# A change to a kernel

A Trainium2 kernel in raw Bass. Each change is traced through the code before it is run; then its result is given, and at the end why.

## The inputs

From the reference program:

~~~python
D_MODEL = 1024
BATCH = 1
SEQ = 128
DEPTH = 2
DEC_BATCH = 1
DEC_SEQ = 512
PAST_LEN = 128
GRID_W = 64
D_A = D_MODEL
FOURIER_GROUPS = 4
FOURIER_GROUP_DIM = D_A // FOURIER_GROUPS
D_B = D_MODEL
CONV_K = 3
FC_IN = 2 * D_A + 4 * D_B
SSD_EXPAND = 2
SSD_D_INNER = SSD_EXPAND * D_MODEL
SSD_HEAD_DIM = 64
SSD_HEADS = SSD_D_INNER // SSD_HEAD_DIM
SSD_GROUPS = 8
SSD_D_STATE = 128
SSD_CONV_DIM = SSD_D_INNER + 2 * SSD_GROUPS * SSD_D_STATE
SSD_IN = SSD_D_INNER + SSD_CONV_DIM + 2 * SSD_HEADS
CHUNK = 128
EPS = 1e-6
kernel_name = "hybrid_fourier_shortconv_ssd_diffusion_step"
_drawn_inputs = setup_inputs
def setup_inputs(seed: int = 0) -> dict:
    key = jax.random.key(seed)
    ks = jax.random.split(key, 24)
    nrm = lambda k, shape, s: jax.random.normal(k, shape, jnp.float32) * s
    ne = (DEPTH + 1) // 2
    no = DEPTH // 2
    dt0 = jnp.exp(jax.random.uniform(ks[14], (no, 2, SSD_HEADS), jnp.float32,
                                     minval=math.log(1e-3), maxval=math.log(1e-1)))
    return {
        "x_prompt": nrm(ks[0], (BATCH, SEQ, D_MODEL), 1.0),
        "x_sample": nrm(ks[1], (DEC_BATCH, DEC_SEQ, D_MODEL), 1.0),
        "state_ssm": nrm(ks[2], (DEC_BATCH, no, 2, SSD_HEADS, SSD_HEAD_DIM, SSD_D_STATE), 0.3),
        "c": nrm(ks[3], (DEC_BATCH, D_MODEL), 1.0),
        "c_ctx": nrm(ks[4], (D_MODEL,), 1.0),
        "w_mod": nrm(ks[5], (DEPTH, D_MODEL, 3 * D_MODEL), D_MODEL ** -0.5),
        "b_mod": nrm(ks[6], (DEPTH, 3 * D_MODEL), 0.02),
        "norm_g": 1.0 + nrm(ks[7], (DEPTH, D_MODEL), 0.02),
        "fc_w_in": nrm(ks[8], (ne, D_MODEL, FC_IN), D_MODEL ** -0.5),
        "fc_conv_w": nrm(ks[9], (ne, CONV_K, D_B), CONV_K ** -0.5),
        "fc_w_out": nrm(ks[10], (ne, D_A + D_B, D_MODEL), (D_A + D_B) ** -0.5),
        "ssd_w_in": nrm(ks[11], (no, D_MODEL, SSD_IN), D_MODEL ** -0.5),
        "ssd_conv_w": nrm(ks[12], (no, CONV_K, SSD_CONV_DIM), CONV_K ** -0.5),
        "ssd_conv_b": nrm(ks[13], (no, SSD_CONV_DIM), 0.02),
        "ssd_dt_bias": dt0 + jnp.log(-jnp.expm1(-dt0)),
        "ssd_a_log": jnp.log(jax.random.uniform(ks[15], (no, 2, SSD_HEADS), jnp.float32, minval=1.0, maxval=16.0)),
        "ssd_d": 1.0 + nrm(ks[16], (no, SSD_HEADS), 0.1),
        "ssd_norm_g": 1.0 + nrm(ks[17], (no, SSD_D_INNER), 0.02),
        "ssd_w_out": nrm(ks[18], (no, SSD_D_INNER, D_MODEL), SSD_D_INNER ** -0.5),
        "final_norm_g": 1.0 + nrm(ks[19], (D_MODEL,), 0.02),
    }
def setup_inputs(seed=0):
    import zlib
    import numpy as np
    out = dict(_drawn_inputs(seed))
    spreads = {}
    factors = {'ssd_d': 4.353, 'ssd_norm_g': 6.856, 'final_norm_g': 2.801}
    for name, (base, spread) in spreads.items():
        noise = np.random.default_rng([zlib.crc32(name.encode()), seed]).standard_normal(out[name].shape)
        drawn = base * np.exp(spread * noise) if base else spread * noise
        out[name] = jnp.asarray(drawn.astype(out[name].dtype))
    for name, factor in factors.items():
        out[name] = (out[name] * factor).astype(out[name].dtype)
    return out
~~~

## The kernel

This version passes the check below. Parts that the changes do not touch are left out, as marked.

~~~python
from contextlib import ExitStack
import concourse.bass as bass
from concourse import mybir
F32 = mybir.dt.float32
F32R = mybir.dt.float32r
ALU = mybir.AluOpType
ACT = mybir.ActivationFunctionType
P = 128
D = 1024
KT = D // P
LAT, CTX = 512, 128
TOK = LAT + CTX
# ... lines 13 to 23 left out
G = 8
# ... lines 25 to 30 left out
class Chain:
    def __init__(self, eng, sem, base=0):
        self.eng, self.sem, self.base, self.n = eng, sem, base, 0
    def tick(self, ins):
        self.n += 1
        ins.then_inc(self.sem, 1)
    def sync(self):
        self.eng.wait_ge(self.sem, self.base + self.n)
def build_step(nc, A, outs):
    y_prompt, y_sample, new_state = outs
    mod_scr = nc.dram_tensor("mod_scr", (4, 2, D), F32, kind="Internal").ap()
    x1_scr = nc.dram_tensor("x1_scr", (P, NT * D), F32, kind="Internal").ap()
    l_scr = nc.dram_tensor("l_scr", (64, TOK), F32, kind="Internal").ap()
# ... lines 44 to 46 left out
    wm_src = [A["w_mod"][l].rearrange("(p t) n -> p t n", t=KT) for l in range(2)]
    wout_src = [A[n][0].rearrange("(k p) n -> p k n", p=P) for n in ("fc_w_out", "ssd_w_out")]
    ctx = ExitStack()
    with ctx:
        def sb(name, shape, dt=F32):
            return ctx.enter_context(nc.sbuf_tensor(name, shape, dt))
        def sem(name):
            return ctx.enter_context(nc.semaphore(name))
        PS = ctx.enter_context(nc.psum_tensor("PS", [P, 8, 512], F32))
# ... lines 56 to 59 left out
        h_hi = sb("h_hi", [P, KT, TOK], F32R)
        h_lo = sb("h_lo", [P, KT, TOK], F32R)
# ... lines 62 to 65 left out
        group_sum = cst[:, 3 * P:3 * P + 2]
        ones = sb("ones", [P, P])
        cond = sb("cond", [P, 2, KT])
        par1 = sb("par1", [P, P])
        par2 = sb("par2", [P, 72])
        ss_mod = sb("ss_mod", [P, 2, 2, KT])
# ... lines 72 to 77 left out
        def carve(off, *dims):
            n = 1
            for d in dims:
                n *= d
            assert off + n <= NBIG, (off, dims)
            v = big[:, off:off + n]
            if len(dims) == 2:
                return v.rearrange("p (a b) -> p a b", a=dims[0])
            if len(dims) == 3:
                return v.rearrange("p (a b c) -> p a b c", a=dims[0], b=dims[1])
            if len(dims) == 4:
                return v.rearrange("p (a b c d) -> p a b c d", a=dims[0], b=dims[1], c=dims[2])
            return v
        x = carve(0, NT, D)
        yT = carve(5120, 16, TOK)
# ... lines 93 to 99 stand in the diff
        mod_sb = carve(25220, 2, 512)
        praw = carve(21504 + 2048, 2, P)
        praw3 = carve(23808, P)
# ... lines 103 to 116 left out
        bias_rows = carve(20480, D)
        xn1 = carve(5120, 2, D)
        xT1 = carve(5120 + 2048, KT, TOK)
        gtmp = carve(25100, 2, 512)
        fin_g = carve(17408, D)
        sq_junk = carve(15360, 2, D)
        dtw_raw = carve(24000, KT, 64)
# ... lines 124 to 154 left out
        GT = take(G, GTW)
        CPG = take(G, 16)
# ... lines 157 to 164 left out
        d_in = carve(12400 + 4416, HEADS)
        landed = [sem(f"landed{i}") for i in range(RING)]
        hi_ready, lo_ready, unit_used = sem("hi_ready"), sem("lo_ready"), sem("unit_used")
# ... lines 168 to 174 stand in the diff
        cond_ready, ones_ready, par_T, par_ready = sem("cond_ready"), sem("ones_ready"), sem("par_T"), sem("par_ready")
        sq_done, ms_done, rstd_done, xn_done = sem("sq_done"), sem("ms_done"), sem("rstd_done"), sem("xn_done")
        xt_ready, xt_done, v_done, hh_done, h_ready = sem("xt_ready"), sem("xt_done"), sem("v_done"), sem("hh_done"), sem("h_ready")
        h_odd_ready = sem("h_odd_ready")
        xtb_done = sem("xtb_done")
        fdone, ub_ready, gd_ready, q_ready, ab_act, ab_dve = sem("fdone"), sem("ub_ready"), sem("gd_ready"), sem("q_ready"), sem("ab_act"), sem("ab_dve")
        ld_ready, ya_done, dft_landed = sem("ld_ready"), sem("ya_done"), sem("dft_landed")
        conv_step, yb_done = sem("conv_step"), sem("yb_done")
        modw_landed, acc_step, red_ready, row_copied, row_stored, bias_landed = (
            sem("modw_landed"), sem("acc_step"), sem("red_ready"), sem("row_copied"), sem("row_stored"), sem("bias_landed"))
        bias_zeroed = sem("bias_zeroed")
        x_back, gate_landed = sem("x_back"), sem("gate_landed")
        yh_done, yl_done, y_even_used = sem("yh_done"), sem("yl_done"), sem("y_even_used")
        out_ready, out_evac, x_updated = sem("out_ready"), sem("out_evac"), sem("x_updated")
        p3_landed, stored = sem("p3_landed"), sem("stored")
        mod_step = sem("mod_step")
        exponent_ready = sem("exponent_ready")
        w_done, w_full = sem("w_done"), sem("w_full")
        cpg_ready, cp0_ready, dt_rows = sem("cpg_ready"), sem("cp0_ready"), sem("dt_rows")
        (dtw_landed, tot_copied, bc_landed, dtw_hi, dtw_lo, dtp_ready, cum_ready, lt_ready, tab_dve, tab_act, tables_ready) = (sem(n) for n in (
            "dtw_landed", "tot_copied", "bc_landed", "dtw_hi", "dtw_lo", "dtp_ready", "cum_ready", "lt_ready", "tab_dve", "tab_act", "tables_ready"))
        (proj_free, z_ready, zth_done, cen_done, tap_step, th_done, conv_done, grp_done) = (sem(n) for n in (
            "proj_free", "z_ready", "zth_done", "cen_done", "tap_step", "th_done", "conv_done", "grp_done"))
        (tr_ready, tok_done, h0_landed, h_T, hs0_done, cb_ready, cbm_done, xw_done, st_ready, st_done, hd_done) = (sem(n) for n in (
            "tr_ready", "tok_done", "h0_landed", "h_T", "hs0_done", "cb_ready", "cbm_done", "xw_done", "st_ready", "st_done", "hd_done"))
        (sc_ready, sc_done, small_stored, m_done, exp_done, g_done, y_ready, t_done, pool_step, u_done, a_step, gz_done) = (sem(n) for n in (
            "sc_ready", "sc_done", "small_stored", "m_done", "exp_done", "g_done", "y_ready", "t_done", "pool_step", "u_done", "a_step", "gz_done"))
        (sqy_done, msy_done, ry_done, yn_done, ytr_ready, yt_done, fg_landed, fin_done) = (sem(n) for n in (
            "sqy_done", "msy_done", "ry_done", "yn_done", "ytr_ready", "yt_done", "fg_landed", "fin_done"))
        y_stored = [sem(f"y_stored{i}") for i in range(2)]
        lfb_landed = [sem(f"lfb_landed{i}") for i in range(2)]
        block = ctx.enter_context(nc.Block())
        def split_hi(act, u, slot):
            act.wait_ge(landed[slot], 16 * (u // RING + 1) if isinstance(u, int) else u[1])
            un = u if isinstance(u, int) else u[0]
            if not isinstance(u, int) or u >= RING:
                act.wait_ge(unit_used, un - (RING - 1))
            act.activation(w_hi[:, slot, :], raw_w[:, slot, :], ACT.Copy).then_inc(hi_ready, 1)
        def split_lo(dve, u, slot):
            un = u if isinstance(u, int) else u[0]
            dve.wait_ge(hi_ready, un + 1)
            dve.tensor_tensor(w_lo[:, slot, :], raw_w[:, slot, :], w_hi[:, slot, :].bitcast(F32),
                              ALU.subtract).then_inc(lo_ready, 1)
# ... lines 218 to 226 left out
        def h_wait(eng, layer, kt):
            eng.wait_ge(h_odd_ready if kt % 2 else h_ready, KT // 2 * layer + kt // 2 + 1)
        def channel_tile(pe, slot, pair):
            for kt in range(KT):
                ws = slice(kt * P, (kt + 1) * P)
                for n, (w, h) in enumerate(((w_hi, h_hi), (w_hi, h_lo), (w_lo, h_hi))):
                    for s in range(2):
                        mm = pe.matmul(PS[:, 2 * pair + s, 0:HALF], w[:, slot, ws], h[:, kt, s * HALF:(s + 1) * HALF],
                                       start=(kt == 0 and n == 0), stop=(kt == KT - 1 and n == 2))
            mm.then_inc(unit_used, 1)
        def norm_act(act):
            junk = carve(20480, D)
            for t in range(NT + 2):
                if t < NT:
                    act.wait_ge(x_landed[t], 16)
                    if t:
                        act.wait_ge(sq_done, t)
                    act.activation(junk, x[:, t, :], ACT.Square, accum_out=ssq[:, t:t + 1]).then_inc(sq_done, 1)
                if t >= 2:
                    act.wait_ge(xt_ready, t - 1)
                    b = 2 * (t % 2)
                    act.activation(xT0[:, :, (t - 2) * P:(t - 1) * P],
                                   PS[:, b:b + 2, :].rearrange("p b (k n) -> p (b k) n", n=P),
                                   ACT.Copy).then_inc(xt_done, 1)
        def norm_pool(pool, layer):
            for t in range(NT):
                n = NT * layer + t
                pool.wait_ge(sq_done, n + 1)
                pool.tensor_scalar(rstd[:, n:n + 1], ssq[:, n:n + 1], 1.0 / D, EPS, ALU.mult, ALU.add).then_inc(ms_done, 1)
                pool.wait_ge(ms_done, n + 1)
                pool.tensor_tensor(rstd[:, n:n + 1], rstd[:, n:n + 1], half_neg[:, :], ALU.pow).then_inc(rstd_done, 1)
        def norm_dve_tile(dve, layer, xnb, t):
            n = NT * layer + t
            dve.wait_ge(rstd_done, n + 1)
            if t >= 2:
                dve.wait_ge(xt_ready, n - 1)
            dve.tensor_scalar(xnb[:, t % 2, :], x[:, t, :], rstd[:, n:n + 1], None, ALU.mult).then_inc(xn_done, 1)
        def norm_pe_tile(pe, t):
            pe.wait_ge(xn_done, t + 1)
            if t >= 2:
                pe.wait_ge(xt_done, t - 1)
            b = 2 * (t % 2)
            for k in range(KT):
# ... lines 270 to 295 stand in the diff
                pool.tensor_tensor(h_lo[:, k, :], xT0[:, k, :], h_hi[:, k, :].bitcast(F32), ALU.subtract).then_inc(h_odd_ready, 1)
        def h_act(act, k):
            act.wait_ge(v_done, 2 * (k + 1))
            act.activation(h_hi[:, k, :], xT0[:, k, :], ACT.Copy).then_inc(hh_done, 1)
# ... lines 300 to 316 left out
        def out_split_dst(layer, q):
            if q in RING_STEPS[layer]:
                return y_hi[:, q % 2, :], y_lo[:, q % 2, :]
            return h_hi[:, q - 8, :], h_lo[:, q - 8, :]
# ... lines 321 to 332 left out
        def y_split_act(act, layer, q):
# ... lines 334 to 338 left out
            act.activation(out_split_dst(layer, q)[0], out_src(layer, q), ACT.Copy).then_inc(yh_done, 1)
        def y_split_dve(dve, layer, q):
            dve.wait_ge(yh_done, SPLIT_BASE[layer] + SPLITS[layer].index(q) + 1)
            hi, lo = out_split_dst(layer, q)
            dve.tensor_tensor(lo, out_src(layer, q), hi.bitcast(F32), ALU.subtract).then_inc(yl_done, 1)
# ... lines 344 to 354 left out
        def residual(dve, layer, hh, t):
# ... lines 356 to 366 left out
            dve.tensor_tensor(gtmp[:, t % 2, :], PS[:, (5 * hh + t) % 8, :], gate[:, int(t == NT - 1), 512 * hh:512 * hh + 512],
                              ALU.mult).then_inc(out_evac, 1)
            dve.wait_ge(out_evac, 10 * layer + 5 * hh + t + 1)
            xs = x[:, t, 512 * hh:512 * hh + 512]
            dve.tensor_tensor(xs, xs, gtmp[:, t % 2, :], ALU.add).then_inc(x_updated, 1)
# ... lines 372 to 398 left out
        def out_pe(pe, layer):
            u0 = (OUT0, OUT1)[layer]
            steps = list(range(24)) if layer == 0 else list(range(16)) + list(range(24, 32))
            for q in steps:
                hh, kt = q // 16, q % 16
                first, last = ((0, 15), (0, 15) if layer == 0 else (8, 7))[hh]
                if layer == 0 and q == 20:
                    pe.wait_ge(p3_landed, 16)
                    pe.wait_ge(out_evac, 4)
                    pe.transpose(PS[:, 3, 0:32], praw3[0:32, :], ident[0:32, 0:32]).then_inc(mod_T, 1)
# ... lines 409 to 453 left out
        def tile_square_act(act, t):
            junk = carve(17408, D)
# ... lines 456 to 458 left out
        def tile_mod_act(act, t):
# ... lines 460 to 462 left out
            for k in range(4):
                e = act.activation(xT1[:, k, t * P:(t + 1) * P], PS[:, TPAIR[t], k * P:(k + 1) * P], ACT.Identity,
                                   bias=ss_mod[:, 0, c, k:k + 1], scale=ss_mod[:, 1, c, k:k + 1])
            e.then_inc(xt_done, 1)
        def tile_hi_act(act, t):
            act.wait_ge(xt_done, NT + t + 1)
            act.wait_ge(xtb_done, t + 1)
            act.activation(h_hi[:, :, t * P:(t + 1) * P], xT1[:, :, t * P:(t + 1) * P], ACT.Copy).then_inc(hh_done, 1)
        def tile_mod_dve(dve, t):
# ... lines 472 to 474 left out
            for k in range(4, KT):
                e = dve.tensor_scalar(xT1[:, k, t * P:(t + 1) * P], PS[:, TPAIR[t] + 1, (k - 4) * P:(k - 3) * P],
                                      ss_mod[:, 1, c, k:k + 1], ss_mod[:, 0, c, k:k + 1], ALU.mult, ALU.add)
            e.then_inc(xtb_done, 1)
        def tile_lo(eng, t, k0, done):
            eng.wait_ge(hh_done, KT + t + 1)
            ks, ts = slice(k0, k0 + 4), slice(t * P, (t + 1) * P)
            eng.tensor_tensor(h_lo[:, ks, ts], xT1[:, ks, ts], h_hi[:, ks, ts].bitcast(F32), ALU.subtract).then_inc(done, 1)
        def tile_wait(pe, t):
            pe.wait_ge(h_ready, KT // 2 + t + 1)
            pe.wait_ge(h_odd_ready, KT // 2 + t + 1)
        def tail_act(act):
# ... lines 487 to 496 left out
            out_next_unit(act, split_hi, OUT0 + 12)
            tile_mod_act(act, 3)
            out_next_unit(act, split_hi, OUT0 + 13)
            tile_square_act(act, 4)
            tile_hi_act(act, 3)
            tile_mod_act(act, 4)
            tile_hi_act(act, 4)
            out_next_unit(act, split_hi, OUT0 + 14)
            out_next_unit(act, split_hi, OUT0 + 15)
        def tail_dve(dve):
            dve.wait_ge(mod_T, 5)
            dve.tensor_copy(ss_mod[:, 0], PS[:, 3, 0:16].rearrange("p (c j) -> p c j", c=2)).then_inc(mod_ready, 1)
            dve.scalar_tensor_tensor(out=ss_mod[:, 1], in0=PS[:, 3, 16:32].rearrange("p (c j) -> p c j", c=2), scalar=1.0,
                                     in1=par2[:, 8:16].unsqueeze(1).to_broadcast([P, 2, KT]), op0=ALU.add, op1=ALU.mult).then_inc(mod_ready, 1)
            residual(dve, 0, 1, 0)
            norm_dve_tile(dve, 1, xn1, 0)
            residual(dve, 0, 1, 1)
            tile_mod_dve(dve, 0)
            norm_dve_tile(dve, 1, xn1, 1)
            tile_lo(dve, 0, 0, h_ready)
            residual(dve, 0, 1, 2)
            tile_mod_dve(dve, 1)
            norm_dve_tile(dve, 1, xn1, 2)
            tile_lo(dve, 1, 0, h_ready)
            residual(dve, 0, 1, 3)
            tile_mod_dve(dve, 2)
            norm_dve_tile(dve, 1, xn1, 3)
            tile_lo(dve, 2, 0, h_ready)
            out_next_unit(dve, split_lo, OUT0 + 12)
            residual(dve, 0, 1, 4)
            tile_mod_dve(dve, 3)
            out_next_unit(dve, split_lo, OUT0 + 13)
            norm_dve_tile(dve, 1, xn1, 4)
            tile_lo(dve, 3, 0, h_ready)
            conv_params_dve(dve)
            tile_mod_dve(dve, 4)
            tile_lo(dve, 4, 0, h_ready)
            out_next_unit(dve, split_lo, OUT0 + 14)
            out_next_unit(dve, split_lo, OUT0 + 15)
        def tail_pool(pool):
            for t in range(NT):
                n = NT + t
                pool.wait_ge(sq_done, n + 1)
                pool.tensor_scalar(rstd[:, n:n + 1], ssq[:, n:n + 1], 1.0 / D, EPS, ALU.mult, ALU.add).then_inc(ms_done, 1)
# ... lines 541 to 545 left out
        def early_sp(sp, j):
            if j == 4:
# ... lines 548 to 552 left out
                sp.wait_ge(cb_ready, 2 * G)
                sp.wait_ge(tr_ready, 5 * G)
                sp.wait_ge(conv_done, 4 * G)
# ... lines 556 to 562 left out
            sp.dma_start(h_lo[:, 2 * j:2 * j + 2, :].bitcast(F32), y_scr[:, 2 * j:2 * j + 2, :]).then_inc(y_back[j], 16)
        def early_act(act, k):
            act.wait_ge(y_back[k // 2], 16)
            act.activation(h_hi[:, k, :], h_lo[:, k, :].bitcast(F32), ACT.Copy).then_inc(eh_done, 1)
        def early_dve(dve, k):
            dve.wait_ge(eh_done, k + 1)
            dve.tensor_tensor(h_lo[:, k, :], h_lo[:, k, :].bitcast(F32), h_hi[:, k, :].bitcast(F32), ALU.subtract).then_inc(el_done, 1)
        def early_pe(pe, k):
            if k == 0:
                pe.wait_ge(proj_free, 9 * G)
            if k % 2 == 0:
                pe.wait_ge(lo_ready, OUT1 + k // 2 + 1)
            pe.wait_ge(el_done, k + 1)
            for t in range(4):
                out_tile(pe, 1, k, t)
        y_back = [sem(f"y_back{i}") for i in range(8)]
# ... lines 579 to 610 stand in the diff
                for n, (w, h) in enumerate(((w_hi, h_hi), (w_hi, h_lo), (w_lo, h_hi))):
# ... lines 612 to 618 stand in the diff
            for t in range(3):
                norm_pe_tile(pe, t)
            pe.wait_ge(par_landed, 16 * PAR_DMAS)
            pe.transpose(PS[:, 6, 0:P], praw[:, 0, :], ident)
            pe.transpose(PS[:, 6, P:P + 72], praw[0:72, 1, :], ident[0:72, 0:72]).then_inc(par_T, 1)
            for t in range(3, NT):
                norm_pe_tile(pe, t)
            pe.wait_ge(cond_padded, 1)
# ... lines 627 to 640 stand in the diff
                pe.wait_ge(act_freed, 4 * i + k - 1)
                channel_tile(pe, k, k % 2)
            pe.wait_ge(ub_ready, 2 * i + 2)
# ... lines 644 to 648 left out
            for b, src in enumerate((2, 3, 0, 1, None)):
                if b == 4:
                    pe.wait_ge(q_ready, i + 1)
                for kt in range(2):
                    lhs = ut[:, kt, LAT:TOK] if src is None else ub[:, kt, src * P:(src + 1) * P]
# ... lines 654 to 665 left out
        def fourier_act(act, i, first):
            for k in range(4):
                act.wait_ge(unit_used, 4 * i + k + 1)
                src = pair_view(2 if first and k == 2 else k % 2)
                if k < 2:
                    if not first:
                        act.wait_ge(gd_ready, 5 * i)
                    act.activation(halves(ut[:, k, :]), src, ACT.Copy).then_inc(act_freed, 1)
                else:
                    if not first:
                        act.wait_ge(ya_done, 2 * i)
                    act.activation(halves(sz_a[:, k - 2, :]), src, ACT.Silu).then_inc(act_freed, 1)
                split_hi(act, unit(RING, i, 4, k), k)
# ... lines 679 to 681 left out
            act.activation(d02_sb, PS[:, 4, 0:2 * HG], ACT.Copy).then_inc(q_ready, 1)
            if not first:
                act.wait_ge(ld_ready, 2 * i)
            for b, r in ((2, 0), (3, 2), (4, 4)):
                act.wait_ge(gd_ready, 5 * i + b + 1)
                both = PS[:, 4 + b % 4, 0:2 * HG].rearrange("p (c m) -> p c m", c=2)
                act.activation(ab[:, r, 0:2, :], both[:, :, 0:P], ACT.Copy)
                act.activation(ab[:, r, 2:4, :], both[:, :, P:0:-1], ACT.Copy).then_inc(ab_act, 1)
        def fourier_dve(dve, i, first):
            ch = Chain(dve, fdone, 4 * i)
            for k in range(4):
                if k < 2:
# ... lines 694 to 703 left out
                    dve.tensor_tensor(ub[:, k, 0:P], e01[:, k, 0:P], e01[:, k, P:256], ALU.add).then_inc(ub_ready, 1)
# ... lines 705 to 722 left out
            for kt in range(2):
# ... lines 724 to 729 left out
                dve.tensor_tensor(yt[:, 0, LAT:TOK], PS[:, (6, 4)[kt], 0:P], sz_a[:, kt, LAT:TOK], ALU.mult).then_inc(ya_done, 1)
# ... lines 731 to 754 left out
        def mod_pool(pool):
# ... lines 756 to 764 left out
            for n in range(16):
                chunk, tp = n // 4, n % 4
                if n == 0:
                    pool.wait_ge(h_ready, KT // 2)
                    pool.wait_ge(h_odd_ready, KT // 2)
                else:
                    pool.wait_ge(acc_step, 4 * n)
                src = wm_src[0][:, :, 2048:3072] if chunk == 0 else wm_src[1][:, :, 1024 * (chunk - 1):1024 * chunk]
                pool.dma_start(mod_w, src[:, 2 * tp:2 * tp + 2, :]).then_inc(modw_landed, 16)
# ... lines 774 to 791 left out
        def conv_act(act, i, first, last):
            for p in range(8):
                act.wait_ge(unit_used, C0 + 8 * i + p + 1)
                src = pair_view(p % 2)
                j = p % 2
                if p < 2:
# ... lines 798 to 801 left out
                    act.activation(halves(cv_c[:, j, :]), src, ACT.Copy).then_inc(act_freed, 1)
                if p == 3:
# ... lines 804 to 806 left out
                    act.activation(mod_row, PS[:, 4, :], ACT.Copy).then_inc(row_copied, 1)
                if p >= 6:
                    if not first:
                        act.wait_ge(yb_done, 2 * i)
                    act.activation(halves(sz_b[:, j, :]), src, ACT.Silu).then_inc(act_freed, 1)
                split_hi(act, unit(C0 + RING, i, 8, p), p % 4)
        def conv_dve(dve, i, first, last):
            ch = Chain(dve, conv_step, CONV_DVE * i)
            for p in range(8):
                j = p % 2
                src = pair_view(p % 2)
# ... lines 818 to 868 left out
        def lfb_load(sp, g, c, slot):
            src = l_scr.rearrange("(g r) t -> g r t", r=8)[bass.ds(g, 1), :, c * P:(c + 1) * P]
# ... lines 871 to 888 left out
        def dt_weights_act(act):
            act.wait_ge(unit_used, OUT0 + 12)
            act.wait_ge(dtw_landed, 16)
            src = dtw_raw.rearrange("p k (d g h) -> p k d g h", d=2, g=G)
# ... lines 893 to 900 left out
        def conv_params_dve(dve):
# ... lines 902 to 904 left out
            for i in range(4):
                src = p1[:, :, i:16:2] if i < 2 else p1[:, :, 16 + 8 * (i - 2):24 + 8 * (i - 2)]
# ... lines 907 to 1104 left out
        class Body:
            def __init__(self, i, par, ssd=True, proj=True):
                self.i, self.par, self.ssd, self.proj = i, par, ssd, proj
                self.g = 2 * i + par
                self.n = self.g + 1
                self.np = (par + 1) % 2
                self.static = isinstance(i, int)
            def steps(self, engine):
                for step in PROLOGUE if not self.ssd else BODY[engine] if self.proj else LAST[engine]:
                    name = step.rstrip("0123456789")
                    yield name, [int(d) for d in step[len(name):]]
            def unit(self, k):
                return 12 * self.i + (IN1 + 6 * (self.par + 1) + k), (6 * (self.par + 1) + k) % RING
            def split_unit(self, k):
                c = IN1 + 6 * (self.par + 1) + k + 4
                if self.static:
                    return c + 12 * self.i
                return (12 * self.i + c, 48 * self.i + 16 * (c // RING + 1))
            def count2(self, c):
                m = 5 * self.par + c
                return 5 * self.i + m // 2, m % 2
        def ssd_pe(pe, B):
            g, n = B.g, B.n
            b0 = 5 * g
            for ev, a in B.steps("PE"):
# ... lines 1130 to 1149 left out
                elif ev == "Z":
                    t, half = a
# ... lines 1152 to 1226 left out
        def ssd_act(act, B):
# ... lines 1228 to 1235 left out
            for ev, a in B.steps("ACT"):
# ... lines 1237 to 1244 left out
                src = pair_view(pair)
# ... lines 1246 to 1301 left out
        def ssd_dve(dve, B):
# ... lines 1303 to 1311 left out
            for ev, a in B.steps("DVE"):
# ... lines 1313 to 1321 left out
                if ev == "tap":
                    cpn = cp[:, B.np, :]
                    cv_ = cvx[:, k, :] if k < 3 else cvC[:, B.np, :]
                    src = pair_view(pair)
# ... lines 1326 to 1338 left out
                elif ev == "sz":
# ... lines 1340 to 1343 left out
                    dve.scalar_tensor_tensor(out=sz[:, k, :], in0=zth[:, k % 2, :], scalar=1.0, in1=zs,
                                             op0=ALU.add, op1=ALU.mult).then_inc(proj_free, 1)
# ... lines 1346 to 1356 left out
                elif ev == "cbm":
                    dve.wait_ge(cb_ready, 2 * g + k + 1)
                    m, src = (4, PS[:, 7, :].rearrange("p (c l) -> p c l", c=4)) if k == 0 else (1, PS[:, 5, 0:P].unsqueeze(1))
# ... lines 1360 to 1362 left out
                elif ev == "G":
# ... lines 1364 to 1372 left out
                    dve.tensor_tensor(gm[:, r, :, :], ea[:, r, :, :], wt[:, r, :, :], ALU.mult).then_inc(g_done, 1)
                elif ev == "hup":
                    dve.wait_ge(st_ready, 3 * g + k + 1)
                    dve.wait_ge(hd_done, 3 * g + k + 1)
                    dve.tensor_tensor(hs[:, k + 1, :], PS[:, (4, 5, 4)[k], :], hd, ALU.add).then_inc(st_done, 1)
                elif ev == "yt":
# ... lines 1379 to 1381 left out
                    dve.tensor_tensor(yo.rearrange("p (h q) -> p h q", h=8), PS[:, (6, 4)[k % 2], :].rearrange("p (h q) -> p h q", h=8),
                                      heads(EL, 8, k), ALU.mult).then_inc(t_done, 1)
                elif ev == "ya":
# ... lines 1385 to 1388 left out
                    dve.tensor_tensor(aa[:, r, :], PS[:, (7, 5)[k % 2], 0:256], uu[:, r, :], ALU.add).then_inc(a_step, 1)
                    dve.wait_ge(a_step, b0 + k + 1)
                    dve.tensor_tensor(aa[:, r, :], aa[:, r, :], sz[:, k, :], ALU.mult).then_inc(gz_done, 1)
        def ssd_pool(pool, B):
# ... lines 1393 to 1405 left out
            for ev, a in B.steps("Pool"):
# ... lines 1407 to 1414 left out
                elif ev == "W":
# ... lines 1416 to 1418 left out
                    pool.tensor_tensor(wt[:, r, :, :], cbm[:, 1, k, :].unsqueeze(1).to_broadcast([P, 4, P]),
                                       table(tab, DTO + 4, 4)[:, k, :].unsqueeze(2).to_broadcast([P, 4, P]), ALU.mult).then_inc(w_done, 1)
# ... lines 1421 to 1427 left out
                elif ev == "u":
# ... lines 1429 to 1435 left out
                    else:
# ... lines 1437 to 1439 left out
                        pool.tensor_tensor(uu[:, r, :], uu[:, r, :], yo[:, 0:256], ALU.add).then_inc(u_done, 1)
                elif ev == "rs":
                    pool.wait_ge(sqy_done, b0 + k + 1)
                    pool.tensor_tensor(ry[:, r:r + 1], ssy[:, r:r + 1], eps_col[:, :], ALU.add).then_inc(msy_done, 1)
# ... lines 1444 to 1451 left out
        def ssd_sp(sp, B):
            g, n = B.g, B.n
            b0 = 5 * g
            for ev, a in B.steps("SP"):
# ... lines 1456 to 1462 left out
                if ev == "ld":
                    u, slot = B.unit(k)
                    sp.wait_ge(lo_ready, u + 3)
                    if B.static and n + 1 >= G:
# ... lines 1467 to 1469 left out
                elif ev == "lfb":
                    if B.static and g == G - 1 and k >= 3:
# ... lines 1472 to 1475 left out
                elif ev == "nst":
# ... lines 1477 to 1479 left out
                    if not (B.static and g + 1 == G):
# ... lines 1481 to 1487 left out
        def all_groups(eng, part):
            part(eng, Body(-1, 1, ssd=False))
            with eng.Fori(0, 3) as i:
                part(eng, Body(i, 0))
                part(eng, Body(i, 1))
            part(eng, Body(3, 0))
            part(eng, Body(3, 1, proj=False))
        PAR_DMAS = 6
        def fc_col(u):
            if u < 16:
                i, k = u // 4, u % 4
                return (0, 0, D, D)[k] + P * (2 * i + k % 2)
            i, p = (u - 16) // 8, (u - 16) % 8
            return (3 * D, 4 * D, 2 * D, 5 * D)[p // 2] + P * (2 * i + p % 2)
# ... lines 1502 to 1507 left out
        def _(sp):
# ... lines 1509 to 1512 left out
            sp.dma_start(praw[96:128, 0, :], A["ssd_conv_b"].rearrange("a (t n) -> (a t) n", n=P)).then_inc(par_landed, 16)
            sp.dma_start(praw[0:16, 1, :], A["norm_g"].rearrange("a (t n) -> (a t) n", n=P)).then_inc(par_landed, 16)
            sp.dma_start(praw[16:40, 1, :], A["fc_conv_w"].rearrange("a k (t n) -> (a k t) n", n=P)).then_inc(par_landed, 16)
# ... lines 1516 to 1536 stand in the diff
                for k in range(4):
                    sp.wait_ge(lo_ready, 4 * i + k + 1)
                    sp.dma_start(raw_w[:, k, :], fc_src[:, :, fc_col(4 * i + 4 + k):fc_col(4 * i + 4 + k) + P]).then_inc(landed[k], 16)
            for k in range(4):
                sp.wait_ge(lo_ready, 12 + k + 1)
                sp.dma_start(raw_w[:, k, :], fc_src[:, :, fc_col(16 + k):fc_col(16 + k) + P]).then_inc(landed[k], 16)
            for i in range(4):
                for p in range(8):
                    u = C0 + 8 * i + p + 4
                    sp.wait_ge(lo_ready, u - 3)
                    if u < OUT0:
                        src = fc_src[:, :, fc_col(u):fc_col(u) + P]
                        sp.dma_start(raw_w[:, u % 4, :], src).then_inc(landed[u % 4], 16)
# ... lines 1550 to 1570 left out
            sp.dma_start(x1_scr[:, 0:4 * D], x[:, 0:4, :].rearrange("p t d -> p (t d)")).then_inc(y_stored[0], 16)
            sp.dma_start(x1_scr[:, 4 * D:5 * D], x[:, 4, :]).then_inc(y_stored[1], 16)
# ... lines 1573 to 1575 left out
            all_groups(sp, ssd_sp)
            sp.wait_ge(y_ready, 5 * G)
            sp.wait_ge(u_done, 5 * G)
# ... lines 1579 to 1581 left out
            sp.wait_ge(yt_done, 1 + 5 * G)
# ... lines 1583 to 1585 left out
            for v in range(8, N_OUT):
                sp.wait_ge(lo_ready, OUT1 + v - 3)
                out_load(sp, 1, v)
                if v == 9:
                    sp.wait_ge(yl_done, SPLIT_BASE[1] + 4)
                    sp.wait_ge(small_stored, 16 + 32 * G)
                    sp.dma_start(x[:, 0:4, :], x1_scr[:, 0:4 * D].rearrange("p (t d) -> p t d", d=D)).then_inc(x_back, 16)
                    sp.dma_start(x[:, 4, :], x1_scr[:, 4 * D:5 * D]).then_inc(x_back, 16)
# ... lines 1594 to 1605 left out
        def _(pe):
# ... lines 1607 to 1611 left out
            with pe.Fori(1, 4) as i:
                conv_pe(pe, i, False, False)
            pe.wait_ge(act_freed, 31)
# ... lines 1615 to 1621 stand in the diff
        def _(act):
# ... lines 1623 to 1641 stand in the diff
                fourier_act(act, i, False)
            conv_act(act, 0, True, False)
            for q in range(2):
                y_split_act(act, 0, q)
# ... lines 1646 to 1650 left out
            all_groups(act, ssd_act)
# ... lines 1652 to 1654 left out
                if t >= 2:
                    act.wait_ge(sq_done, 10 + t - 1)
                act.activation(sq_junk[:, t % 2, :], x[:, t, :], ACT.Square, accum_out=ssq[:, 10 + t:11 + t]).then_inc(sq_done, 1)
# ... lines 1658 to 1682 stand in the diff
                fourier_dve(dve, i, False)
            conv_dve(dve, 0, True, False)
            for q in range(2):
# ... lines 1686 to 1692 left out
            all_groups(dve, ssd_dve)
            out_dve(dve, 1)
            dve.wait_ge(fg_landed, 16)
            for t in range(NT + 1):
                if t < NT:
                    residual(dve, 1, 1, t)
                if t >= 1:
                    dve.wait_ge(rstd_done, 10 + t)
                    dve.scalar_tensor_tensor(out=x[:, t - 1, :], in0=x[:, t - 1, :], scalar=rstd[:, 9 + t:10 + t], in1=fin_g,
                                             op0=ALU.mult, op1=ALU.mult).then_inc(fin_done, 1)
        @block.gpsimd
        def _(pool):
            pool.memset(condp, 0.0).then_inc(pad_zeroed, 1)
# ... lines 1706 to 1718 left out
            all_groups(pool, ssd_pool)
            norm_pool(pool, 2)
def constants():
# ... lines 1722 to 1728 left out
    half = np.arange(P + 1)
    sin_half = np.sin(th)[:, half]
    sin_half[:, [0, P]] = 0
    grp = np.concatenate([np.cos(th)[:, half], sin_half], 1) / 16
# ... lines 1733 to 1760 left out
~~~

## The check

Each version is built for the chip and then run in the instruction-level simulator with its race detector on. The run must end, and the outputs must be finite and agree with the reference within bounds. A version can fail by a data race, a semaphore race, a deadlock, NaN or inf, wrong values, a read of memory that it has not written, or a refusal by the build. The simulator fills memory that was never written with NaN and refuses most reads of bytes that still belong to an earlier tile. The race detector takes semaphore waits and drains, with what follows from them, as order. Queue order serves between TensorE's matmuls and transposes, except in the row-tile case below; on another engine it does not order a compute instruction's write after an earlier compute instruction's read, whatever the distance. It also counts as data races, when nothing orders them, two engines on one PSUM bank and 32-partition quadrant, reads included; two matmuls from different row tiles of one tiling mode into one bank and quadrant; and two Pool instructions in which different Q7 cores both read or both write the same 16 partitions, the cores being counted from each operand's start partition. A wait on an engine's compute instruction covers its earlier compute instructions. Most reads of SBUF or PSUM bytes last written under another tensor's name are refused, padding included.

## Change 1, to the kernel above

~~~diff
--- before.py
+++ after.py
@@ -93,7 +93,7 @@
         mod_w = carve(15360, 2, D)
         acc = carve(17408, 2, D)
         gate = carve(19456, 2, D)
-        wm = [carve(5120 + 4096 * n, 2, KT, 256) for n in range(2)]
+        wm = carve(5120, KT, 2, 512)
         condp = carve(21504, KT, 32)
         xn = carve(5120 + 8192, 2, D)
         xT0 = carve(15360, KT, TOK)
@@ -168,7 +168,7 @@
         act_freed, dve_freed = sem("act_freed"), sem("dve_freed")
         cond_landed, par_landed = sem("cond_landed"), sem("par_landed")
         x_landed = [sem(f"x_landed{i}") for i in range(NT)]
-        wm_landed = [sem(f"wm_landed{i}") for i in range(2)]
+        wm_landed = [sem(f"wm_landed{i}") for i in range(4)]
         cst_landed, pad_zeroed, cond_padded, ss_step, ss_ready = (
             sem("cst_landed"), sem("pad_zeroed"), sem("cond_padded"), sem("ss_step"), sem("ss_ready"))
         wm_used, mod_copied, mod_T, mod_ready = sem("wm_used"), sem("mod_copied"), sem("mod_T"), sem("mod_ready")
@@ -270,26 +270,27 @@
                 mm = pe.transpose(PS[:, b + k // 4, (k % 4) * P:(k % 4 + 1) * P], xn[:, t % 2, k * P:(k + 1) * P], ident)
             mm.then_inc(xt_ready, 1)
         def ss_dve(dve, c):
-            ks = slice(2 * c, 2 * c + 2)
-            sel = PS[:, 7, 8 * c:8 * c + 8].rearrange("p (s k c) -> p s c k", s=2, c=2)
+            ks = slice(4 * c, 4 * c + 4)
+            sel = PS[:, 6, 0:16].rearrange("p (s k c) -> p s c k", s=2, c=2)
             dve.wait_ge(mod_T, c + 1)
             bias = par2[:, 56:72].rearrange("p (s k) -> p s k", s=2)[:, :, ks]
             for s in range(2):
-                e = dve.tensor_tensor(ss_mod[:, s, :, ks], sel[:, s], bias[:, s].unsqueeze(1).to_broadcast([P, 2, 2]), ALU.add)
+                e = dve.tensor_tensor(ss_mod[:, s, :, ks], sel[:, s], bias[:, s].unsqueeze(1).to_broadcast([P, 2, 4]), ALU.add)
             e.then_inc(ss_step, 1)
             dve.wait_ge(ss_step, c + 1)
             dve.scalar_tensor_tensor(out=ss_mod[:, 1, :, ks], in0=ss_mod[:, 1, :, ks], scalar=1.0,
-                                     in1=par2[:, ks].unsqueeze(1).to_broadcast([P, 2, 2]), op0=ALU.add, op1=ALU.mult).then_inc(ss_ready, 1)
+                                     in1=par2[:, ks].unsqueeze(1).to_broadcast([P, 2, 4]), op0=ALU.add, op1=ALU.mult).then_inc(ss_ready, 1)
         def h_dve(dve, c):
             dve.wait_ge(ss_ready, c + 1)
             if c == 0:
                 dve.wait_ge(xt_done, NT)
-            for k in (2 * c, 2 * c + 1):
+            for k in range(4 * c, 4 * c + 4):
                 for seg, (a, b) in enumerate(SEGS):
                     dve.tensor_scalar(xT0[:, k, a:b], xT0[:, k, a:b], ss_mod[:, 1, seg, k:k + 1], ss_mod[:, 0, seg, k:k + 1],
                                       ALU.mult, ALU.add).then_inc(v_done, 1)
-            dve.wait_ge(hh_done, 2 * c + 1)
-            dve.tensor_tensor(h_lo[:, 2 * c, :], xT0[:, 2 * c, :], h_hi[:, 2 * c, :].bitcast(F32), ALU.subtract).then_inc(h_ready, 1)
+                if k % 2:
+                    dve.wait_ge(hh_done, k)
+                    dve.tensor_tensor(h_lo[:, k - 1, :], xT0[:, k - 1, :], h_hi[:, k - 1, :].bitcast(F32), ALU.subtract).then_inc(h_ready, 1)
         def h_pool(pool):
             for k in range(1, KT, 2):
                 pool.wait_ge(hh_done, k + 1)
@@ -579,32 +580,27 @@
         ye = [cvx[:, 0, :], cvx[:, 1, :], cvx[:, 2, :], th]
         eh_done, el_done = sem("eh_done"), sem("el_done")
         def mod_pe(pe, c):
-            pe.wait_ge(wm_landed[c % 2], 32 * (c // 2) + 32)
-            if c:
-                pe.wait_ge(mod_copied, c)
             for half in range(2):
-                for q in range(4):
-                    t = 4 * half + q
-                    mm = pe.matmul(PS[32 * q:32 * q + 32, 6, :].rearrange("p (s n) -> p s n", s=2), condp[:, t, :], wm[c % 2][:, :, t, :],
-                                   start=(half == 0), stop=(half == 1))
+                pe.wait_ge(wm_landed[2 * c + half], 64)
+                for s in range(2):
+                    for q in range(4):
+                        t = 4 * half + q
+                        mm = pe.matmul(PS[32 * q:32 * q + 32, 6 + s, :], condp[:, t, :], wm[:, t, s, :],
+                                       start=(half == 0), stop=(half == 1))
             mm.then_inc(wm_used, 1)
         def mod_T_pe(pe, c):
             pe.wait_ge(mod_copied, c + 1)
-            if c:
-                pe.wait_ge(ss_step, c)
-            for j in range(4):
-                mm = pe.matmul(PS[:, 7, 8 * c + 2 * j:8 * c + 2 * j + 2], mod_sb[:, c % 2, j * P:(j + 1) * P], group_sum,
+            for j in range(8):
+                mm = pe.matmul(PS[:, 6, 2 * j:2 * j + 2], mod_sb[:, j // 4, (j % 4) * P:(j % 4 + 1) * P], group_sum,
                                start=True, stop=True)
             mm.then_inc(mod_T, 1)
         def mod_copy_act(act, c):
             act.wait_ge(wm_used, c + 1)
-            if c >= 2:
-                act.wait_ge(mod_T, c - 1)
-            act.activation(mod_sb[:, c % 2, :], PS[:, 6, :], ACT.Copy).then_inc(mod_copied, 1)
-        def unit_part_pe(pe, u, c):
-            if c == 0:
+            act.activation(mod_sb, PS[:, 6:8, :], ACT.Copy).then_inc(mod_copied, 1)
+        def unit_part_pe(pe, u, kts):
+            if kts[0] == 0:
                 pe.wait_ge(lo_ready, u + 1)
-            for kt in (2 * c, 2 * c + 1):
+            for kt in kts:
                 if u == 0:
                     h_wait(pe, 0, kt)
                 ws = slice(kt * P, (kt + 1) * P)
@@ -612,7 +608,7 @@
                     for s in range(2):
                         mm = pe.matmul(PS[:, 2 * u + s, 0:HALF], w[:, u, ws], h[:, kt, s * HALF:(s + 1) * HALF],
                                        start=(kt == 0 and n == 0), stop=(kt == KT - 1 and n == 2))
-            if c == 3:
+            if kts[-1] == KT - 1:
                 mm.then_inc(unit_used, 1)
         def start_pe(pe):
             pe.wait_ge(cst_landed, 16)
@@ -627,14 +623,14 @@
             pe.wait_ge(par_ready, 2)
             mod_pe(pe, 0)
             mod_T_pe(pe, 0)
-            for c in range(4):
-                if c < 3:
-                    mod_pe(pe, c + 1)
-                unit_part_pe(pe, 0, c)
-                if c < 3:
-                    mod_T_pe(pe, c + 1)
-                unit_part_pe(pe, 1, c)
-                unit_part_pe(pe, 2, c)
+            unit_part_pe(pe, 0, range(0, 4))
+            pe.wait_ge(ss_step, 1)
+            mod_pe(pe, 1)
+            unit_part_pe(pe, 1, range(0, 2))
+            mod_T_pe(pe, 1)
+            unit_part_pe(pe, 1, range(2, 4))
+            for u, kts in ((2, range(0, 4)), (0, range(4, 8)), (1, range(4, 8)), (2, range(4, 8))):
+                unit_part_pe(pe, u, kts)
         def fourier_pe(pe, i, first):
             for k in range(3 if first else 0, 4):
                 pe.wait_ge(lo_ready, 4 * i + k + 1)
@@ -1516,21 +1512,19 @@
             sp.dma_start(praw[40:56, 1, :], A["ssd_norm_g"].rearrange("a (t n) -> (a t) n", n=P)).then_inc(par_landed, 16)
             sp.dma_start(praw[56:72, 1, :], A["b_mod"].rearrange("a (t n) -> (a t) n", n=P)[0:16, :]).then_inc(par_landed, 16)
             def chunk_load(c):
-                if c >= 2:
-                    sp.wait_ge(wm_used, c - 1)
-                for s in range(2):
-                    sp.dma_start(wm[c % 2][:, s], wm_src[0][:, :, 1024 * s + 256 * c:1024 * s + 256 * c + 256]).then_inc(wm_landed[c % 2], 16)
+                for t in range(KT):
+                    src = wm_src[0][:, t, 0:2 * D].rearrange("p (s n) -> p s n", s=2)[:, :, 512 * c:512 * c + 512]
+                    sp.dma_start(wm[:, t], src).then_inc(wm_landed[2 * c + t // 4], 16)
             def first_load(u):
                 sp.dma_start(raw_w[:, u, :], fc_src[:, :, fc_col(u):fc_col(u) + P]).then_inc(landed[u], 16)
             chunk_load(0)
             first_load(0)
             first_load(1)
+            first_load(2)
+            sp.wait_ge(wm_used, 1)
             chunk_load(1)
-            first_load(2)
-            chunk_load(2)
-            chunk_load(3)
             first_load(3)
-            sp.wait_ge(wm_used, 4)
+            sp.wait_ge(wm_used, 2)
             sp.dma_start(dft_g, A["dft_group"]).then_inc(dft_landed, 16)
             sp.dma_start(dft_l, A["dft_token"]).then_inc(dft_landed, 16)
             for i in (0, 1, 2):
@@ -1615,7 +1609,9 @@
             pe.wait_ge(dve_freed, 16)
             out_pe(pe, 0)
             first_units_pe(pe)
-            all_groups(pe, ssd_pe)
+            ssd_pe(pe, Body(-1, 1, ssd=False))
+            for g in range(G):
+                ssd_pe(pe, Body(g // 2, g % 2, proj=g < G - 1))
             pe.wait_ge(yt_done, 1 + 5 * G)
             out_pe(pe, 1)
         @block.scalar
@@ -1623,19 +1619,18 @@
             act.dma_start(cst[:, :], A["consts"]).then_inc(cst_landed, 16)
             act.dma_start(cond[:, 0, :], A["c"].rearrange("a (p t) -> (a p) t", t=KT)).then_inc(cond_landed, 16)
             act.dma_start(cond[:, 1, :], A["c_ctx"].rearrange("(p t) -> p t", t=KT)).then_inc(cond_landed, 16)
+            norm_act(act)
             act.wait_ge(cond_landed, 32)
             act.activation(cond[:, :, :], cond[:, :, :], ACT.Silu).then_inc(cond_ready, 1)
-            norm_act(act)
+            split_hi(act, 0, 0)
             mod_copy_act(act, 0)
-            split_hi(act, 0, 0)
             split_hi(act, 1, 1)
-            for c in range(4):
-                h_act(act, 2 * c)
-                if c < 3:
-                    mod_copy_act(act, c + 1)
-                h_act(act, 2 * c + 1)
-                if c == 0:
-                    split_hi(act, 2, 2)
+            for k in range(4):
+                h_act(act, k)
+            split_hi(act, 2, 2)
+            mod_copy_act(act, 1)
+            for k in range(4, KT):
+                h_act(act, k)
             split_hi(act, 3, 3)
             fourier_act(act, 0, True)
             with act.Fori(1, 4) as i:
@@ -1658,25 +1653,23 @@
         @block.vector
         def _(dve):
             dve.memset(ones[:, :], 1.0).then_inc(ones_ready, 1)
-            for t in range(3):
+            for t in range(4):
                 norm_dve_tile(dve, 0, xn, t)
+            dve.wait_ge(par_T, 1)
+            dve.tensor_scalar(par1[:, :], PS[:, 6, 0:P], 0.5, None, ALU.mult).then_inc(par_ready, 1)
+            dve.tensor_copy(par2[:, :], PS[:, 6, P:P + 72]).then_inc(par_ready, 1)
+            norm_dve_tile(dve, 0, xn, 4)
             dve.wait_ge(pad_zeroed, 1)
             dve.wait_ge(cond_ready, 1)
             dve.tensor_copy(condp.rearrange("p t c -> p c t")[:, 0:2, :], cond[:, :, :]).then_inc(cond_padded, 1)
-            norm_dve_tile(dve, 0, xn, 3)
-            dve.wait_ge(par_T, 1)
-            dve.tensor_scalar(par1[:, :], PS[:, 6, 0:P], 0.5, None, ALU.mult).then_inc(par_ready, 1)
-            dve.tensor_copy(par2[:, :], PS[:, 6, P:P + 72]).then_inc(par_ready, 1)
+            split_lo(dve, 0, 0)
             dve.wait_ge(par_ready, 2)
-            norm_dve_tile(dve, 0, xn, 4)
-            split_lo(dve, 0, 0)
             ss_dve(dve, 0)
+            split_lo(dve, 1, 1)
             h_dve(dve, 0)
-            split_lo(dve, 1, 1)
             split_lo(dve, 2, 2)
-            for c in range(1, 4):
-                ss_dve(dve, c)
-                h_dve(dve, c)
+            ss_dve(dve, 1)
+            h_dve(dve, 1)
             split_lo(dve, 3, 3)
             fourier_dve(dve, 0, True)
             with dve.Fori(1, 4) as i:
~~~

### Trace

1. The hunks in order.
 - `wm` becomes one buffer `carve(5120, KT, 2, 512)`.
 - `wm_landed` grows from 2 semaphores to 4.
 - `ss_dve` reads bank 6 columns 0:16 instead of bank 7, over 4 k per chunk; `h_dve` loops over 4 k.
 - `mod_pe` writes banks 6 and 7, `mod_T_pe` does 8 matmuls into bank 6, `mod_copy_act` copies both banks, and `unit_part_pe` takes a kt list.
 - `start_pe` runs two chunks (c = 0, 1) instead of four.
 - SP loads 8 DMAs per chunk and its last wait becomes `wm_used` 2.
 - PE's `all_groups` is unrolled.
 - ACT and DVE start orders are rearranged. `wm_used`, `mod_copied`, `mod_T`, `ss_step` and `ss_ready` now have half the increments in the start section.

2. Space and shapes of `wm`. 8·2·512 = 8192, so columns 5120 to 13312. The old pair ended at 5120 + 8192, the same place, and `xn` starts at 13312. The load source is `[P, 2, 512]` and `wm[:, t]` is `[P, 2, 512]`. Both agree.

3. Load counts. Chunk c increments `wm_landed[2 * c + t // 4]`: four DMAs of 16 each make 64, and `pe.wait_ge(wm_landed[2 * c + half], 64)` asks for exactly the full total, so partial completions cannot satisfy it. Could chunk 1 overwrite `wm` under chunk 0's matmuls? SP issues `sp.wait_ge(wm_used, 1)` first, and that increment sits on the last matmul of `mod_pe(0)`, which covers the earlier ones.

4. The accumulation in banks 6 and 7. For each s and q, half 0 has `start` and half 1 adds. The four q outputs lie in four different 32-partition quadrants, and s chooses the bank, so every open group has its own bank and quadrant. The Trainium skill's PSUM page has `first_mm` clear bits per bank and written quadrants, so no group clears another's bits. K is the full 128 partitions, so there are no separate row tiles.

5. Reuse of bank 6.
 - The parameter transposes fill columns 0:200. DVE copies them out and PE waits `par_ready` 2 before `mod_pe(0)`.
 - `mod_T_pe(0)` overwrites bank 6 only after `mod_copied` 1.
 - `ss_dve(0)` reads it after `mod_T` 1, and its second read carries `ss_step`. PE waits `ss_step` 1 before `mod_pe(1)`.
 - Meanwhile `unit_part_pe` for u = 0, 1, 2 uses banks 0–1, 2–3 and 4–5.
 
 No two engines meet in bank 6 or 7 on these lines.

6. `mod_sb`. The copy takes `PS[:, 6:8, :]`, shape `[P, 2, 512]`, into the same shape. Does ACT's second copy race with PE's reads of the first? `mod_copy_act(1)` waits `wm_used` 2, and that matmul comes after `mod_T_pe(0)` on PE, so the wait covers those reads.

7. Index layout. Matmul j writes columns 2j and 2j+1 from `mod_sb[:, j // 4, ...]`, so the 16 columns are (s, k, c) with k = 4. `sel[:, s]` is `[P, 2, 4]`, which matches `ss_mod[:, s, :, ks]` and the broadcast. Chunk 1 covers features 512 to 1023, that is k = 4..7.

8. Deadlock check of the new start order.
 - DVE does norm tiles 0..3; tile 3 needs `xt_ready` 2. Next it waits `par_T`, which PE gives after tiles 0..2, then does tile 4, which needs `xt_ready` 3.
 - ACT finishes `norm_act`, needing `xt_ready` 5. PE's tiles 3 and 4 come before its wait on `cond_padded`, so this ends, and then `cond_ready` follows.
 - DVE writes `condp`, PE runs `mod_pe(0)`, and `wm_used` becomes 1.
 - ACT: `split_hi(0)`, `mod_copy_act(0)`, `split_hi(1)`. DVE: `split_lo(0)`, `ss_dve(0)`, `split_lo(1)`, `h_dve(0)`. ACT's `h_act` 0..3 need `v_done` up to 8, which `h_dve(0)` supplies.
 
 This first round runs through.

9. The h split. For odd k, DVE waits `hh_done` k, the count given by `h_act(k - 1)`. For k = 1, `h_act(0)` needs `v_done` 2 and 4 are already in. For k = 7, `hh_done` 7 needs `v_done` 14 and 16 are in.

10. Second chunk. PE: units 0 (kt 0..3), wait `ss_step` 1, `mod_pe(1)`, unit 1 (kt 0, 1), then `mod_T_pe(1)` waiting on `mod_copied` 2. ACT reaches `mod_copy_act(1)` after `h_act(3)` and `split_hi(2)`; `raw_w` unit 2 was loaded before SP's wait. `ss_dve(1)` then gets `mod_T` 2. `unit_used` is incremented by the last parts of units 0, 1 and 2 in that order. SP's `wm_used` 2 is reached. The start section completes with `wm_used` = 2, `mod_copied` = 2, `mod_T` = 2.

11. Do later users of these shortened counters still agree? `mod_T` has one later use in the printed code. In `out_pe(pe, 0)` at `q == 20`, `pe.transpose(PS[:, 3, 0:32], praw3[0:32, :], ...)` carries `then_inc(mod_T, 1)`. The reader in `tail_dve` begins with `dve.wait_ge(mod_T, 5)`.

12. The old total. Before the change, `start_pe` called `mod_T_pe(0)` and then c + 1 = 1, 2, 3: four increments. The transpose was the fifth, which is why the constant is 5. `mod_T_pe` uses one increment per call.

13. The new total. `start_pe` calls `mod_T_pe(pe, 0)` and `mod_T_pe(pe, 1)`: two increments. The transpose brings 3. The change contains no hunk at `tail_dve`, so the wait remains 5. Could another increment lie in omitted lines? The old sum of 4 + 1 accounts exactly for 5, and the 32 transposed columns come from that one instruction. Nothing printed supplies the missing two.

14. Consequence. DVE halts at the head of `tail_dve`, before the layer-0 residuals of the second half. `tile_mod_dve`, `tile_lo` and `norm_dve_tile(dve, 1, ...)` stand behind it. ACT's `tile_hi_act` needs `xtb_done` from DVE, and PE's `tile_wait` needs `h_ready` counts 5 and above, which DVE's `tile_lo(..., h_ready)` gives. `mod_T` is incremented only on PE, and its remaining printed increments have already fired. The wait is never met.

15. Remaining places. PE's unrolled groups give the same sequence: g = 0..7 as `Body(g // 2, g % 2)`, the last with `proj=False`. Part of `ssd_pe` is in omitted lines, but this comes after the tail. `ss_ready` is waited only at 1 and 2 in the printed lines.

16. Weighing. The new buffers, banks and start order close on printed waits. The one fault is the count 3 against 5, independent of schedule, met in the layer-0 tail before the SSD groups. The forecast is a hang.

Verdict before the run: it deadlocks (chance of passing: 3 in 100).

### Result

The version deadlocked.

~~~text
DeadlockException: Deadlock detected!
simulate(): machine quiescent with 54 timeline(s) still parked — deadlock:
  core 0 I-10128: parked on SemWait { wait: SyncWait { sync_type: semaphore, id: 133, ant_name: Some("sq_done"), wait_mode: sem_ge_imm, wait_value: Some(6), wait_reg: None }, receive_overhead_ns: 35 }
  core 0 I-228: parked on SemWait { wait: SyncWait { sync_type: semaphore, id: 169, ant_name: Some("x_updated"), wait_mode: sem_ge_imm, wait_value: Some(10), wait_reg: None }, receive_overhead_ns: 0 }
  core 0 I-2625: parked on SemWait { wait: SyncWait { sync_type: semaphore, id: 136, ant_name: Some("xn_done"), wait_mode: sem_ge_imm, wait_value: Some(6), wait_reg: None }, receive_overhead_ns: 29 }
[cut]
~~~

## Trying a fix

Steps 11 to 14 found this fault: `dve.wait_ge(mod_T, 5)` against three increments. Pool's `sq_done` 6 and PE's `xn_done` 6 await the stalled second-half layer-0 residuals and tile norm; `x_updated` 10 needs all ten residuals. The cut message shows no `mod_T` line. The wait must ask for 3.

~~~diff
--- before.py
+++ after.py
@@ -506,5 +506,5 @@
             out_next_unit(act, split_hi, OUT0 + 15)
         def tail_dve(dve):
-            dve.wait_ge(mod_T, 5)
+            dve.wait_ge(mod_T, 3)
             dve.tensor_copy(ss_mod[:, 0], PS[:, 3, 0:16].rearrange("p (c j) -> p c j", c=2)).then_inc(mod_ready, 1)
             dve.scalar_tensor_tensor(out=ss_mod[:, 1], in0=PS[:, 3, 16:32].rearrange("p (c j) -> p c j", c=2), scalar=1.0,
~~~

Two `mod_T_pe` calls and the transpose at `q == 20` give 3, so the wait ends exactly after the transpose into bank 3 and cannot pass early. No space or other count changes. The remaining risk lies behind the old stall: a left-out reader of a shortened counter, or the unrolled PE groups, whose bodies are partly left out and were never reached. The unrolled sequence matches the old one, so a pass is likely. Chance of passing: 87 in 100.

The patched version passed the check.

The run confirms that at least three `mod_T` increments arrive and that no second fault hid behind the stall in the simulator; the patched version was not run on a chip. The patch cures the fault: DVE still waits for the transpose that fills bank 3. It adds no order, gives up no part of the change, and the printed lines show no other place to mend.

## Why change 1 failed

A wait for at least a count ends only if the increments ever made reach it. Before the change the four calls of `mod_T_pe` and the transpose gave exactly 5, so the wait was met, and only after the transpose. A chip would hang too: the Trainium skill's hang-debugging page lists unsatisfiable semaphore waits as a cause.

The trace in hindsight. Steps 11 to 13 decided it, and they hold; the hang at 5 and the pass at 3 agree with their count. Step 13 rested partly on left-out lines holding no further `mod_T` increment, and the pass settles that at least 3 arrive. The pass also settles, in the simulator, what steps 3 to 10 and 15 left open about the start order, banks 6 and 7 and the unrolled groups; on a chip they are not run.

To carry over. When a change alters how many times a helper increments a semaphore, recount every later absolute wait on that semaphore, including waits in functions that the diff does not touch.
